# A change to a kernel

A Trainium2 kernel in Tile. Each change is traced through the code before it is run; then its result is given, and at the end why.

## The inputs

From the reference program:

~~~python
D_MODEL = 1024
BATCH = 1
SEQ = 1024
DEPTH = 1
HG_EXPAND = 128
HG_HEADS = D_MODEL // HG_EXPAND
HG_DK = HG_EXPAND
HG_DV = D_MODEL // HG_HEADS
HG_QK = HG_HEADS * HG_DK
HG_WIDTH = HG_HEADS * HG_DV
HG_CHUNK = 64
RET_HEADS = D_MODEL // 256
RET_DK = D_MODEL // RET_HEADS
RET_DV = 2 * RET_DK
RET_QK = RET_HEADS * RET_DK
RET_WIDTH = RET_HEADS * RET_DV
RET_CHUNK = 128
ROPE_BASE = 10000.0
D_FF = 4 * D_MODEL
DEEPNORM_ALPHA = (2 * DEPTH) ** 0.25
DEEPNORM_BETA = (8 * DEPTH) ** -0.25
LN_EPS = 1e-5
HEAD_NORM_EPS = 1e-6
ADA_SCALE = 0.1
IN_SIZES = (HG_QK, HG_QK, HG_WIDTH, HG_WIDTH,
            RET_QK, RET_QK, RET_WIDTH, RET_WIDTH,
            D_MODEL, D_MODEL)
IN_WIDTH = sum(IN_SIZES)
kernel_name = "hgrn2_retention_gated_hybrid_deepnorm_adaln"
_drawn_inputs = setup_inputs
def setup_inputs(seed: int = 0) -> dict:
    key = jax.random.key(seed)
    ks = jax.random.split(key, 20)
    f32 = jnp.float32
    def nrm(k, shape, scale):
        return jax.random.normal(k, shape, f32) * scale
    x = nrm(ks[0], (BATCH, SEQ, D_MODEL), 1.0)
    c = nrm(ks[1], (BATCH, D_MODEL), 1.0)
    positions = jnp.broadcast_to(jnp.arange(SEQ, dtype=jnp.int32), (BATCH, SEQ))
    lb_logits = nrm(ks[2], (DEPTH, HG_QK), 0.5)
    w_ada = nrm(ks[3], (DEPTH, D_MODEL, 6 * D_MODEL), ADA_SCALE * D_MODEL ** -0.5)
    b_ada = nrm(ks[4], (DEPTH, 6 * D_MODEL), 0.01)
    w_in = nrm(ks[5], (DEPTH, D_MODEL, IN_WIDTH), D_MODEL ** -0.5)
    w_pa = nrm(ks[6], (DEPTH, HG_WIDTH, D_MODEL), HG_WIDTH ** -0.5)
    w_pb = nrm(ks[7], (DEPTH, RET_WIDTH, D_MODEL), RET_WIDTH ** -0.5)
    w_o = nrm(ks[8], (DEPTH, D_MODEL, D_MODEL), DEEPNORM_BETA * D_MODEL ** -0.5)
    ln1_g = 1.0 + nrm(ks[9], (DEPTH, D_MODEL), 0.02)
    ln1_b = nrm(ks[10], (DEPTH, D_MODEL), 0.02)
    w_up = nrm(ks[11], (DEPTH, D_MODEL, D_FF), D_MODEL ** -0.5)
    b_up = nrm(ks[12], (DEPTH, D_FF), 0.02)
    w_down = nrm(ks[13], (DEPTH, D_FF, D_MODEL), DEEPNORM_BETA * D_FF ** -0.5)
    b_down = nrm(ks[14], (DEPTH, D_MODEL), 0.02)
    ln2_g = 1.0 + nrm(ks[15], (DEPTH, D_MODEL), 0.02)
    ln2_b = nrm(ks[16], (DEPTH, D_MODEL), 0.02)
    return {"x": x, "c": c, "positions": positions, "lb_logits": lb_logits,
            "w_ada": w_ada, "b_ada": b_ada, "w_in": w_in, "w_pa": w_pa, "w_pb": w_pb,
            "w_o": w_o, "ln1_g": ln1_g, "ln1_b": ln1_b, "w_up": w_up, "b_up": b_up,
            "w_down": w_down, "b_down": b_down, "ln2_g": ln2_g, "ln2_b": ln2_b}
def setup_inputs(seed=0):
    import zlib
    import numpy as np
    out = dict(_drawn_inputs(seed))
    spreads = {}
    factors = {'b_ada': 4.632,
     'ln1_g': 2.721,
     'ln1_b': 2.771,
     'b_up': 4.681,
     'b_down': 18.06,
     'ln2_g': 8.215,
     'ln2_b': 8.181}
    for name, (base, spread) in spreads.items():
        noise = np.random.default_rng([zlib.crc32(name.encode()), seed]).standard_normal(out[name].shape)
        drawn = base * np.exp(spread * noise) if base else spread * noise
        out[name] = __import__('jax').numpy.asarray(drawn.astype(out[name].dtype))
    for name, factor in factors.items():
        out[name] = (out[name] * factor).astype(out[name].dtype)
    return out
~~~

## The kernel

This version passes the check below. Parts that the changes do not touch are left out, as marked.

~~~python
import math
from contextlib import ExitStack
from itertools import chain
import numpy as np
import concourse.bass as bass
import concourse.tile as tile
from concourse import mybir
F32 = mybir.dt.float32
F32R = mybir.dt.float32r
I32 = mybir.dt.int32
U8 = mybir.dt.uint8
AF = mybir.ActivationFunctionType
# ... lines 13 to 15 left out
P = 128
T = 1024
D = 1024
KT = D // P
HH = 8
RH = 4
DFF = 4 * D
# ... lines 23 to 28 left out
C_GA, C_GB = 10240, 11264
B_ADA, B_C, B_G1, B_B1, B_UP, B_LB = 0, 48, 56, 64, 72, 104
N_ROWS = 112
S_SHIFT1, S_SCALE1, S_GATE1, S_SHIFT2, S_SCALE2, S_GATE2 = range(6)
K_ID, K_CAUSAL, K_THETA, K_VSC, K_OSC = 0, 128, 256, 257, 289
N_CONST = 321
DOWN_TAIL = 6
N_LARGE = 14
H_SIZES = (2, 8, 32)
# ... lines 38 to 44 stand in the diff
    j = np.arange(P)[:, None]
    i = np.arange(P)[None, :]
    c[:, K_CAUSAL:K_CAUSAL + P] = (i >= j).astype(np.float32)
    lin = np.arange(P, dtype=np.float32) * np.float32(1.0 / (P - 1))
    lin[-1] = 1.0
    c[:, K_THETA] = (10000.0 ** (-lin.astype(np.float64))).astype(np.float32)
    lg = np.log1p(-np.exp2(np.float32(-5.0) - np.arange(RH, dtype=np.float32))).astype(np.float32)
    for h in range(RH):
        for n in range(T // P):
# ... lines 54 to 60 left out
    for n, s in enumerate(H_SIZES):
        o = P + 64 + 192 * n
        half, quad = j // s % 4, j // (4 * s) == r // (2 * s)
        m[:, o:o + 64] = (half == r // s % 2 * 2) & quad
        m[:, o + 64:o + 128] = (half == 1) & quad
        m[:, o + 128:o + 192] = (half == 0) & quad
    return c, m
def weave(a, b, na, nb):
    da = db = False
    ia = ib = 0
    while not (da and db):
        if not da and (db or ia * nb <= ib * na):
            ia += 1
            da = next(a, a) is a
        elif not db:
            ib += 1
            db = next(b, b) is b
def drain(g):
    for _ in g:
        pass
# ... lines 81 to 84 left out
    def tile(self, shape, dtype=F32, **kw):
        n, size = math.prod(shape[1:]), 1 if dtype == U8 else 4
        full = -(-n * size // LINE) * LINE // size
        if full == n:
            return self.pool.tile(list(shape), dtype, **kw)
        t = self.pool.tile([shape[0], full], dtype, **kw)[:, :n]
        return t if len(shape) == 2 else t.rearrange("p (a b) -> p a b", a=shape[1])
class Trunk:
# ... lines 93 to 97 left out
    def later(self, steps, fn):
        self.pend.append([steps, fn])
    def tick(self, flush=False):
        for p in self.pend:
            p[0] -= 1
        while self.pend and (flush or self.pend[0][0] <= 0):
            self.pend.pop(0)[1]()
    def uid(self, s):
        self.n += 1
        return f"{s}_{self.n}"
    def pool(self, name, side=None, stack=None, **kw):
        p = (stack or self.ctx).enter_context(self.tc.tile_pool(name=name, bufs=1, side=side, **kw))
        return p if kw else Pool(p)
    def ps(self, tag, shape=(P, 512)):
        bufs = {"d": 3, "a": 2, "b": 1, "c": 2}[tag]
        t = self.psum.tile([P, 512], F32, tag="ps_" + tag, bufs=bufs, name=self.uid("ps" + tag))
        return t[:shape[0], :shape[1]]
    def ut(self, dt=F32R, k=4):
        t = self.up.tile([P, 2048], dt, tag="U", bufs=N_LARGE, name=self.uid("U"))
        return t.rearrange("p (k t) -> p k t", k=k)
    def ublk(self, k, half):
        hi, lo = self.cb[("B11", "B12", "B21", "B22")[2 * (k // 4) + half]]
        return hi[:, k % 4], lo[:, k % 4]
    def split(self, hi, lo, src):
        self.nc.scalar.activation(hi, src, AF.Copy)
        self.nc.vector.tensor_tensor(lo, src, hi.bitcast(F32), op=ALU.subtract)
    def mm3(self, out, wh, wl, uh, ul, start, stop, more=False):
        mm = self.nc.tensor.matmul
        r = mm(out, wh, uh, start=start, stop=False, skip_group_check=more)
        mm(out, wh, ul, start=False, stop=False, skip_group_check=more)
        return r, mm(out, wl, uh, start=False, stop=stop, skip_group_check=more)
    def pieces(self, w, r0, c0):
        return [w[r0 + 512 * i:r0 + 512 * i + 512, c0:c0 + 256].rearrange("(k p) c -> p k c", p=P) for i in (0, 1)]
    def spec_T(self, w, r0, c0, key, place=("w", "w")):
        tiles = []
        for t in (0, 1):
            ops = []
            for i in (0, 1):
                src = (lambda a, t=t: a[:, :, t * P:(t + 1) * P])
# ... lines 137 to 142 left out
    def spec_1(self, ap, key, place="w"):
        return [ap], [(key, place, [((lambda d, a=ap: d if len(a.shape) == 2 else d.rearrange("p (k c) -> p k c", k=a.shape[1])), 0, (lambda a: a))])]
    def in_turn(self, a, b):
        (pa, ta), (pb, tb) = a, b
        tb = [(key, place, [(d, i + len(pa), s) for d, i, s in ops]) for key, place, ops in tb]
        return pa + pb, [ta[0], tb[0], ta[1], tb[1]]
    def specs_S(self, groups):
        V = self.nc.vector
        out, blocks = [], []
        for w, c0, key, inter in groups:
# ... lines 153 to 167 left out
        for g, (w, c0, key, inter) in enumerate(groups):
            tiles = [(key + ("A12",), "s", blocks[0]["A12"])] if g == 0 else []
# ... lines 170 to 179 left out
        V = self.nc.vector
# ... lines 181 to 235 left out
        t = self.wr.tile([P, 1024], F32, tag="raw", bufs=4, name=self.uid("raw"))
# ... lines 237 to 264 left out
                hi = self.wp.tile([P, 1024], F32R, tag="wh", bufs=3, name=self.uid("wh"))
                lo = self.wp.tile([P, 1024], F32R, tag="wl", bufs=3, name=self.uid("wl"))
# ... lines 267 to 270 left out
    def W(self, key, k=8, ahead=2):
        assert self.w_tiles[self.w_next][1] == key, (self.w_tiles[self.w_next][1], key)
        place = self.w_tiles[self.w_next][2]
        self._split_to(self.w_next + 1 + ahead)
        r = self.w_done.pop(self.w_next)
        self.w_next += 1
        if place in ("raw", "s"):
            return r
        hi, lo = r
        v = (lambda x: x.rearrange("p (k c) -> p k c", k=k))
        return v(hi), v(lo)
    def dense_T(self, wh, wl, half, rhs=None, tag="d"):
        rhs = rhs or self.ublk
        pd = self.ps(tag)
# ... lines 285 to 289 left out
        hi, lo = self.ut(), self.ut()
# ... lines 291 to 295 left out
        V = self.nc.vector
# ... lines 297 to 315 left out
        wh, wl = self.W(key + (name,), ahead=4)
# ... lines 317 to 326 left out
        V = self.nc.vector
        Z = self.ps("c")
        self.product(Z, groups[0][0], "A12", "B21", True)
        for g, (key, use) in enumerate(groups):
# ... lines 331 to 356 left out
        V = self.nc.vector
        Y, X = [self.ps(c) for c in "aacc"], [self.ps(c) for c in "dddb"]
        z, x2, p5 = [], [], []
        def add(bank, kept, t, c):
            V.tensor_tensor(kept, bank, kept, op=ALU.add)
            put(t, c, kept)
        for name, cb, banks, first in (("A12", "B21", Y, True), ("A11", "B11", X, True), ("S1", "T1", Y, True),
                                       ("S2", "T2", X, False), ("S4", "B22", Y, False), ("S3", "T3", X, False),
                                       ("A22", "T4", X, False)):
# ... lines 366 to 414 left out
        sg = self.small[:, 24:32]
        nc.scalar.activation(sg, c, AF.Sigmoid)
        self.cond = self.small[:, 32:40]
        nc.vector.tensor_tensor(self.cond, c, sg, op=ALU.mult)
# ... lines 419 to 445 left out
    def ada_cols(self, acc, sec, k0, nk, plus, pa):
        nc = self.nc
        for j in range(nk):
            nc.tensor.matmul(pa[:, j:j + 1], acc[:, j * P:(j + 1) * P], self.ones, start=True, stop=True)
        c0 = sec * 8 + k0
        nc.vector.scalar_tensor_tensor(self.mod[:, c0:c0 + nk], pa, plus, self.cols[:, B_ADA + c0:B_ADA + c0 + nk],
                                       op0=ALU.add, op1=ALU.add)
    def start(self):
        nc, i = self.nc, self.i
        st = self.st
        wa = i["w_ada"]
        x = i["x"]
        blocks = ("B11", "B12", "B21", "B22")
# ... lines 459 to 488 left out
            accs = [st.tile([P, nk * P], F32, tag="acc", bufs=4, name=self.uid("acc")) for _ in ws]
# ... lines 490 to 515 left out
        banks = [[self.ps("d"), self.ps("d")], [self.ps("d"), self.ps("a")], [self.ps("a"), self.ps("b")]]
# ... lines 517 to 533 left out
        for j, ((wh, wl), bk) in enumerate(zip(wt, banks)):
# ... lines 535 to 540 left out
    def start_end(self, banks, combos):
# ... lines 542 to 549 left out
                sg = self.wp.tile([P, 512], F32, tag="gate", bufs=2, name=self.uid("gate"))
                nc.scalar.activation(sg, banks[m][hf], AF.Sigmoid)
                nc.gpsimd.dma_start(self.gb_d[m][:, hf * 512:hf * 512 + 512], sg)
        drain(combos)
# ... lines 554 to 597 left out
        wh, wl = self.W((what, p, hd))
# ... lines 599 to 603 left out
        for hf in (0, 1):
# ... lines 605 to 613 left out
                sg = self.hp.tile([P, 512], F32, tag="sg", bufs=2, name=self.uid("sg"))
# ... lines 615 to 623 left out
    def h_rec(self, p, hd):
# ... lines 625 to 629 left out
        V = nc.vector
# ... lines 631 to 644 left out
        X = self.hX
# ... lines 646 to 652 left out
        for ln, sz in enumerate(H_SIZES):
# ... lines 654 to 657 left out
            D2 = self.hp.tile([P, 2 * B], F32, tag=f"D{2 * ln + 1}", bufs=1, name=self.uid("D"))
            D4 = self.hp.tile([P, B], F32, tag=f"D{2 * ln + 2}", bufs=1, name=self.uid("D"))
# ... lines 660 to 666 left out
            for bk in range(4):
                pa = self.ps("a", (P, 384))
                for c in (0, 1):
                    n = 2 * bk + c
                    mv = X[:, :, n * P:(n + 1) * P].rearrange("p w (b r) -> p b w r", r=4 * sz)[:, :, :, sz:]
# ... lines 672 to 688 left out
        for hf in (0, 1):
            g = self.hp.tile([P, 512], F32, tag="g", bufs=3, name=self.uid("g"))
            nc.sync.dma_start(g, self.hg_d[h][:, hf * 512:hf * 512 + 512])
            pb = self.ps("b")
            for c in range(4):
                cs = slice(hf * 512 + c * P, hf * 512 + c * P + P)
# ... lines 695 to 698 left out
            for c in range(4):
                n = 4 * hf + c
                cs = slice(n * P, n * P + P)
                vn = v[:, n, hd * P:(hd + 1) * P]
                po = self.ps("c", (P, P))
# ... lines 704 to 710 left out
                    ns = self.hp.tile([P, P], F32, tag="st", bufs=2, name=self.uid("st"))
# ... lines 712 to 717 left out
            sq = self.hp.tile([P, 512], F32, tag="ot", bufs=2, name=self.uid("sq")).rearrange("p (c e) -> p c e", c=4)
            nc.scalar.activation(sq, ob, AF.Square)
            ms = self.hp.tile([P, 4], F32, tag="ms", bufs=2, name=self.uid("ms"))
# ... lines 721 to 727 left out
    def h_out(self, h, hf, ob, g):
        nc = self.nc
        pb = self.ps("b")
        for c in range(4):
            nc.tensor.transpose(pb[:, c * P:(c + 1) * P], ob[:, c, :], self.ident)
        ot = self.hp.tile([P, 512], F32, tag="ot", bufs=2, name=self.uid("ot"))
        nc.vector.tensor_tensor(ot, pb, g, op=ALU.mult)
        nc.gpsimd.dma_start(self.oh_d[h][:, hf * 512:hf * 512 + 512], ot)
    def h_head_rec(self, h):
        for _ in self.h_rec(h // 2, h % 2):
            self.tick()
            yield
        while h == HH - 1 and self.pend:
            self.tick()
            yield
    def gate_proj(self, what, dst, ms):
        nc = self.nc
        for m in ms:
            wh, wl = self.W((what, m // 2, m % 2))
            for hf in (0, 1):
                pd = self.dense_T(wh, wl, hf)
                sg = self.wp.tile([P, 512], F32, tag="gate", bufs=2, name=self.uid("gate"))
                nc.scalar.activation(sg, pd, AF.Sigmoid)
                nc.gpsimd.dma_start(dst[m][:, hf * 512:hf * 512 + 512], sg)
                yield
    def h_merge(self):
        nc = self.nc
        o = []
        for e in range(KT):
            t = self.wr.tile([P, 1024], F32, tag="raw", bufs=4, name=self.uid("ohr"))
            nc.sync.dma_start(t, self.oh_d[e])
            o.append(self.ut(k=2))
            self.split(o[e][:, 0], o[e][:, 1], t)
        yield
        rhs = lambda k, half: (o[k][:, 0, half * 512:half * 512 + 512], o[k][:, 1, half * 512:half * 512 + 512])
        for m in range(KT):
# ... lines 764 to 770 stand in the diff
                nc.gpsimd.dma_start(self.y1_d[m][:, sl], sg)
                yield
    def rotary(self):
        nc = self.nc
        V = nc.vector
        MAG = 12582912.0
        TWO_PI = 2.0 * math.pi
        def parts(v, bits):
# ... lines 779 to 788 left out
        p2 = parts(TWO_PI, (9, 9, 11, None))
        c16 = math.remainder(65536.0, TWO_PI)
        q16 = parts(abs(c16), (8, 8, None))
        sgn = 1.0 if c16 > 0 else -1.0
        W = 256
# ... lines 794 to 798 left out
        for s in range(T // W):
            cs = slice(s * W, (s + 1) * W)
            pi = self.rp.tile([P, W], I32, tag="rot_i", bufs=1, name=self.uid("rot"))
            nc.sync.dma_start(pi, self.i["positions"][0:1, cs].to_broadcast([P, W]))
            a, m, y, n = (self.rp.tile([P, W], F32, tag="rot_" + c, bufs=1, name=self.uid("rot")) for c in "amyn")
# ... lines 804 to 813 left out
            V.scalar_tensor_tensor(a, m, sgn * q16[2], a, op0=ALU.mult, op1=ALU.add)
            reduce(a, n)
            V.tensor_scalar(a, a, 3.1415925, -3.1415925, op0=ALU.min, op1=ALU.max)
            nc.scalar.activation(self.sin[:, cs], a, AF.Sin)
            nc.scalar.activation(y, a, AF.Sin, scale=0.5)
            V.tensor_tensor(y, y, y, op=ALU.mult)
# ... lines 820 to 826 stand in the diff
        q, k = (self.ut(F32, 2) for _ in (0, 1))
        for t, src in ((k, self.rk_d), (q, self.rq_d)):
            nc.sync.dma_start(t, src[h].rearrange("(e p) t -> p e t", p=P))
        nh, nl = self.ut(), self.ut()
        st["q"], st["kn"], st["s"] = q, [], []
        for hf in (0, 1):
            for n in (2 * hf, 2 * hf + 1):
                pb = self.ps("a")
                for c in (0, 1):
                    for e in (0, 1):
                        cc = 2 * n + c
                        nc.tensor.transpose(pb[:, c * 256 + e * P:c * 256 + (e + 1) * P], k[:, e, cc * P:(cc + 1) * P], self.ident)
                self.split(nh[:, n], nl[:, n], pb)
                st["kn"].append(tuple(a[:, n].rearrange("p (c d) -> p c d", c=2) for a in (nh, nl)))
            self.r_scores(h, hf, q, k)
            yield
    def r_scores(self, h, hf, q, k):
        nc = self.nc
        pa = self.ps("a")
        prev = None
        for c in range(4):
            ts = slice(hf * 512 + c * P, hf * 512 + (c + 1) * P)
# ... lines 849 to 856 left out
        sh, sl = self.rt("sh", (P, 4, P), 2, F32R), self.rt("sl", (P, 4, P), 2, F32R)
        self.split(sh, sl, sf)
        self.rst[h]["s"].append((sh, sl))
    def behind(self, a, b):
        self.tc.add_manual_dep(a.ins, b.ins.name, mybir.DependencyInfo(mybir.DependencyClass.NoSync, mybir.DependencyReason.DATA),
                               reason="accumulation groups of one bank in turn")
    def r_v(self, h, n):
# ... lines 864 to 866 left out
        hi, lo = self.rt("vh", (P, 512), 2, F32R), self.rt("vl", (P, 512), 2, F32R)
        sc = self.cst[:, K_VSC + h * 8 + n:K_VSC + h * 8 + n + 1]
        nc.scalar.activation(hi, v, AF.Copy, scale=sc)
        nc.vector.scalar_tensor_tensor(lo, v, sc, hi.bitcast(F32), op0=ALU.mult, op1=ALU.subtract)
        return hi, lo
    def r_head(self, h):
        nc, V = self.nc, self.nc.vector
        mm = nc.tensor.matmul
        v = self.r_v(h, 0)
        yield from self.r_qk(h)
        st = self.rst[h]
        of = [a[:, n] for a in (self.ut(F32), self.ut(F32)) for n in range(4)]
        G = [self.ps("c"), self.ps("c")]
        gs = None
        for n in range(8):
            vh, vl = v
            hf, c = n // 4, n % 4
            if n < 7:
                v = self.r_v(h, n + 1)
                ns = []
                kh, kl = st["kn"][n // 2]
                for e in (0, 1):
                    es = slice(e * P, (e + 1) * P)
                    for i, (l, r) in enumerate(((kh, vh), (kl, vh), (kh, vl))):
                        mm(G[e], l[:, n % 2, es], r, start=n == 0 and i == 0, stop=i == 2, skip_group_check=n > 0)
                    ns.append(self.rt("g", (P, 512), 4))
                    nc.scalar.activation(ns[e], G[e], AF.Copy)
            po = self.ps("b")
            sh, sl = st["s"][hf]
            self.mm3(po, sh[:, c, :], sl[:, c, :], vh, vl, True, n == 0)
            if n > 0:
                for e in (0, 1):
                    mm(po, st["q"][:, e, n * P:(n + 1) * P], gs[e], start=False, stop=e == 1)
# ... lines 900 to 906 stand in the diff
            yield
    def r_norm(self, h, n, of):
        nc, V = self.nc, self.nc.vector
        stat = self.rt("stat", (P, 16), 2)
        b6, mv, rs = stat[:, 0:6], stat[:, 8:10], stat[:, 12:13]
        V.bn_stats(b6, of)
        V.bn_aggr(mv, b6)
# ... lines 914 to 927 stand in the diff
        acc = self.rp.tile([P, 256], F32, tag="adacc", bufs=2, name=self.uid("acc"))
# ... lines 929 to 937 stand in the diff
        nc.tensor.matmul(pr, self.ones, acc, start=True, stop=True)
        br = self.rp.tile([1, 256], F32, tag="brow", bufs=2, name=self.uid("brow"))
# ... lines 940 to 980 stand in the diff
        return t
    def norm_stats(self, stat):
        nc, V = self.nc, self.nc.vector
        mv, rs = stat[:, 16:18], stat[:, 20:21]
        V.bn_aggr(mv, stat[:, 0:12].rearrange("p (c s) -> p c s", c=2))
# ... lines 986 to 992 stand in the diff
        g1 = self.row(op, self.g_d[S_GATE1], "g1")
        xts = []
        def x_rows(t):
            xts.append(self.wr.tile([P, D], F32, tag="raw", bufs=4, name=self.uid("xt")))
            nc.sync.dma_start(xts[t], i["x"][t * P:(t + 1) * P, :])
        x_rows(0)
        x_rows(1)
        def coefs():
            AB = op.tile([P, 16], F32, name="u2AB")
            A, B = AB[:, 0:8], AB[:, 8:16]
            V.tensor_tensor(A, self.cols[:, B_G1:B_G1 + 8], s2, op=ALU.mult)
            V.tensor_tensor(B, self.cols[:, B_B1:B_B1 + 8], s2, op=ALU.mult)
            V.tensor_tensor(B, B, h2, op=ALU.add)
# ... lines 1006 to 1008 left out
            for j in range(2):
                js = slice(j * 512, j * 512 + 512)
                tt = op.tile([P, D], F32, tag="zp", bufs=1, name=self.uid("rb"))
                t0, t1 = tt[:, :512], tt[:, 512:]
                nc.sync.dma_start(t0, self.g_d[S_GATE2][:, js].to_broadcast([P, 512]))
                nc.sync.dma_start(t1, i["b_down"][:, js].to_broadcast([P, 512]))
                V.tensor_tensor(t0, t0, t1, op=ALU.mult)
                V.scalar_tensor_tensor(RB[:, js], RB[:, js], ALPHA, t0, op0=ALU.mult, op1=ALU.add)
            return A, B, RA, RB
        def y_parts(t):
            yh = self.wp.tile([P, 8, P], F32R, tag="wh", bufs=3, name=self.uid("yh"))
# ... lines 1020 to 1038 stand in the diff
                V.scalar_tensor_tensor(z[:, cs], xt[:, cs], ALPHA, z[:, cs], op0=ALU.mult, op1=ALU.add)
                V.bn_stats(stat[:, 6 * ch:6 * ch + 6], z[:, cs])
            mv, rs = self.norm_stats(stat)
            nm = stat[:, 24:25]
            V.scalar_tensor_tensor(nm, mv[:, 0:1], -1.0, rs, op0=ALU.mult, op1=ALU.mult)
            nc.scalar.activation(z, z, AF.Identity, scale=rs, bias=nm)
            if t < 6:
                x_rows(t + 2)
            self.tick()
            if t == 0:
                cf = coefs()
            self.later(1, lambda t=t, z=z: self.out_second(t, z, *cf))
            if t == 6:
                self._split_to(self.w_next + 1)
        self.tick(True)
        drain(self.u2)
    def out_second(self, t, z, A, B, RA, RB):
        nc, V = self.nc, self.nc.vector
        hf, tl = t // 4, t % 4
        ts = slice(tl * P, (tl + 1) * P)
        if tl == 0:
            for q in (0, 1):
                self.u2f[f"B{q + 1}{hf + 1}"] = self.ut(F32)
        for q in (0, 1):
            pt = self.ps("a")
            for k in range(4):
                nc.tensor.transpose(pt[:, k * P:(k + 1) * P], z[:, (4 * q + k) * P:(4 * q + k + 1) * P], self.ident)
            for k in range(4):
                kk = 4 * q + k
# ... lines 1068 to 1070 left out
        V.tensor_tensor(zp, z, RA, op=ALU.mult)
        V.tensor_tensor(zp, zp, RB, op=ALU.add)
# ... lines 1073 to 1083 left out
    def use_square(self, j, tile, last):
        V = self.nc.vector
        h = {}
        def use(m, half, src, bank):
# ... lines 1088 to 1097 left out
                h["S3"] = tile()
                V.tensor_tensor(h["S3"], h[(0, 0)], t, op=ALU.subtract)
                self.keep_h(j, "S3", h["S3"])
            elif name == "L22":
                s1, s2 = h[(1, 0)], tile()
# ... lines 1103 to 1109 left out
                V.tensor_tensor(s4, h[(0, 1)], h["S2"], op=ALU.subtract)
                self.keep_h(j, "S4", s4)
        return use
    def up_plain(self):
        wt = [self.W(("up", 0, t)) for t in (0, 1)]
        places = iter("rrrgggr")
        tile = lambda: (self.tp.tile([P, 512], F32, tag="relu", bufs=3, name=self.uid("relu")) if next(places) == "r" else
                        self.wp.tile([P, 512], F32, tag="gate", bufs=2, name=self.uid("relu")))
        use = self.use_square(0, tile, (1, 1))
        for half in (0, 1):
            for m in (0, 1):
                use(m, half, self.dense_T(*wt[m], half), True)
    def down_seven(self):
        nc, V, i = self.nc, self.nc.vector, self.i
        fp = self.fp
        banks = {"Y": [self.ps(c) for c in "aacc"], "X": [self.ps(c) for c in "dddb"]}
        J = FT // 2
        stages = ((("L12", "R21", "Y", True), ("L11", "R11", "X", True)),
# ... lines 1128 to 1130 left out
        seq = [(s, j, p) for s, st in enumerate(stages) for j in range(J) for p in range(len(st))]
        t2 = [self.ut(F32) for _ in range(J // 4)]
        T2 = [t2[j // 4][:, j % 4] for j in range(J)]
        loaded, parts, raws = {}, {}, {}
# ... lines 1135 to 1138 left out
        def prepare(n):
            s, j, p = seq[n]
            left, right = stages[s][p][:2]
            if n + 3 < len(seq) and n + 3 not in loaded:
                load(n + 3)
            if p == 0 and s < 3:
                raws[j] = self.W(("dn", s, j))
            r = raws.get(j)
            tmp = lambda: self.hp.tile([P, 512], F32, tag="tf", bufs=2, name=self.uid("tf"))
            if right == "R21":
                src = r[0][:, 1]
            elif right == "R11":
                src = r[0][:, 0]
            elif right == "T1":
                src = self.t1 = tmp()
                V.tensor_tensor(src, r[0][:, 512:], r[0][:, :512], op=ALU.subtract)
            elif right == "T2":
                src = T2[j]
                V.tensor_tensor(src, r[1], self.t1, op=ALU.subtract)
            elif right == "R22":
                src = r[0][:, 1]
            elif right == "T3":
                src = tmp()
                V.tensor_tensor(src, r[0][:, 1], r[0][:, 0], op=ALU.subtract)
                V.tensor_tensor(T2[j], r[1], T2[j], op=ALU.subtract)
            else:
                src = T2[j]
            u = self.ut()
            self.split(u[:, 0], u[:, 1], loaded.pop(n))
            self.split(u[:, 2], u[:, 3], src)
            parts[n] = u
        def multiply(n, tts, last):
            s, j, p = seq[n]
            bank, first = stages[s][p][2:]
            u = parts[n]
            for tt in tts:
                ts = slice(tt * P, tt * P + P)
                self.mm3(banks[bank][tt], u[:, 0, ts], u[:, 1, ts], u[:, 2], u[:, 3], first and j == 0, j == J - 1,
                         more=not first)
        rows = [fp.tile([P, D], F32, name=f"row{t}") for t in range(8)]
        stats = fp.tile([P, 8, 32], F32, name="stats")
        lo, up = slice(0, 512), slice(512, 1024)
        consts = {}
        def first_part(t, cs, bank=None):
# ... lines 1183 to 1188 left out
        def second_part(t):
            mv, rs = self.norm_stats(stats[:, t])
# ... lines 1191 to 1197 left out
        def add(bank, t, cs):
            V.tensor_tensor(rows[t][:, cs], rows[t][:, cs], bank, op=ALU.add)
# ... lines 1200 to 1204 left out
        later = []
        for n, (s, j, p) in enumerate(seq):
# ... lines 1207 to 1224 left out
            for tt in range(4):
                X, Y = banks["X"][tt], banks["Y"][tt]
# ... lines 1227 to 1243 left out
def build(ctx, tc, ins, out):
    k = Trunk(ctx, tc, ins, out)
    k.pool("edge", "right").pool.tile([P, 24], F32, name="edge")
    k.up = k.pool("u", "left")
    k.cp = k.pool("const", "left")
    k.wr = k.pool("raw", "left")
# ... lines 1250 to 1253 left out
    k.or_d, k.rg_d = dt("or_d", RH, 512), dt("rg_d", RH, 512)
# ... lines 1255 to 1257 left out
    k.ga_d, k.gb_d, k.y1_d = dt("ga_d", KT), dt("gb_d", KT), dt("y1_d", KT)
# ... lines 1259 to 1261 left out
    k.z2_d = [k.dp.tile([P, D], F32, name=f"z2_d{t}") for t in range(8)]
    k.g_d = {s: k.dp.tile([1, D], F32, name=f"g_d{s}") for s in (S_GATE1, S_GATE2)}
    w_in = ins["w_in"]
# ... lines 1265 to 1268 left out
    for h in range(RH):
        for j in (0, 1):
            light.append((("rg", h, j), C_RG + 512 * h + 256 * j,
                          k.use_gate(lambda m, h=h, j=j: k.rg_d[h][(2 * j + m) * P:(2 * j + m + 1) * P], True)))
# ... lines 1273 to 1275 left out
    del light[8:]
    for h in range(RH):
        kept.append((("rq", h), C_RQ + 256 * h, k.use_turned(k.rq_d[h])))
        kept.append(light.pop(0))
        kept.append((("rk", h), C_RK + 256 * h, k.use_turned(k.rk_d[h])))
        kept.append(light.pop(0))
    first = [k.spec_T(w_in, 0, C_GB + 256 * m, ("gb", m)) for m in (0, 1)]
    plain = []
    for p in range(4):
        q = k.spec_T(w_in, 0, C_HQ + 256 * p, ("hq", p), ("w" if p else "U", "w"))
        f = k.spec_T(w_in, 0, C_HF + 256 * p, ("hf", p))
# ... lines 1287 to 1315 stand in the diff
                   1: [wd[256 * j:256 * j + P, :], wd[256 * j + P:256 * j + 256, up]],
                   2: [two(j, up), wd[256 * j + P:256 * j + 256, lo]]}[st]
            rest.append((pcs, [(("dn", st, j), "raw", None)]))
    wide = [(("hi",), C_HI, k.put_rows(k.hi_d, 0)), (("rv", 0), C_RV, k.put_rows(k.rv_d, 0)),
            (("rv", 1), C_RV + D, k.put_rows(k.rv_d, D))]
    sevens = []
    for key, c0, _ in wide:
        sevens += k.specs_N7(w_in, c0, key)
    sevens += k.specs_S([(w_in, c0, key, key[0] in ("rq", "rk")) for key, c0, _ in kept])
    k.build_stream([first, sevens, plain, rest], {("hq", 0, 0): 1})
    with ExitStack() as sb:
        with ExitStack() as sx:
            k.wp = k.pool("w0", "left", sx)
            with ExitStack() as s:
                k.st = k.pool("start", "right", s)
                begun = k.start()
            k.sp = k.pool("s", "right", sb)
# ... lines 1333 to 1335 left out
        with ExitStack() as se:
            k.ev = k.pool("ev", "left", se)
            k.rp = k.pool("rot", "left", se)
            k.e_bufs = 12
            k.cos = k.rp.tile([P, T], F32, name="cos")
            k.sin = k.rp.tile([P, T], F32, name="sin")
            weave(chain(*(k.natural(key, put) for key, _, put in wide)), k.rotary(), 84, 4)
            drain(k.seven([(key, use) for key, _, use in kept]))
    k.hst = {}
    sw = ExitStack()
    k.wp = k.pool("w", "left", sw)
    k.w_phase = 2
    with ExitStack() as s:
        k.hp = k.pool("h", "right", s)
        drain(k.reload())
        X = k.ut(F32)
        k.hS = [X[:, j].rearrange("p (c i) -> p c i", c=4) for j in range(4)]
        for t in k.hS:
            tc.nc.gpsimd.memset(t, 0.0)
        k.hX = k.ut(F32, 2)
        k.hq = [k.up.tile([P, 2048], F32, tag="U", bufs=N_LARGE, name=f"hq{j}")[:, :1536].rearrange("p (w b) -> p w b", w=3)
                for j in (0, 1)]
        k.hv = [k.ut(F32, 8) for _ in (0, 1)]
        drain(k.h_dense(0))
        gb = k.gate_proj("gb", k.gb_d, range(4, KT))
        for h in range(HH):
            if h + 1 < HH:
                weave(k.h_dense(h + 1), k.h_head_rec(h), 4, 18)
# ... lines 1364 to 1401 stand in the diff
        k.s_bufs = 4
        with ExitStack() as s:
            k.tp = k.pool("tf", "right", s)
            drain(k.second_parts(1))
            k.up_plain()
            drain(k.combos(k.u2f, k.tp))
        sw.close()
        k.hp = k.pool("hparts", "left")
        with ExitStack() as se:
            k.ev = k.pool("ev2", "left", se)
            k.e_bufs = 14
            drain(k.seven(ups))
    k.fp = k.pool("ffn", "left")
    k.down_seven()
_INS = ["x", "c", "positions", "lb_logits", "w_ada", "b_ada", "w_in", "w_pa", "w_pb", "w_o", "ln1_g", "ln1_b",
        "w_up", "b_up", "w_down", "b_down", "ln2_g", "ln2_b"]
def kernel(**inputs):
# ... lines 1419 to 1422 left out
    def put(name, a):
        a = np.ascontiguousarray(a)
        arrays[f"in_{name}"] = a
        aps[name] = nc.dram_tensor(f"in_{name}", a.shape, mybir.dt.from_np(a.dtype), kind="ExternalInput").ap()
# ... lines 1427 to 1440 left out
~~~

## The check

Each version is built for the chip and then run in the instruction-level simulator with its race detector on. The run must end, and the outputs must be finite and agree with the reference within bounds. A version can fail by a data race, a semaphore race, a deadlock, NaN or inf, wrong values, a read of memory that it has not written, or a refusal by the build. The simulator fills memory that was never written with NaN and refuses most reads of bytes that still belong to an earlier tile. Tile gives a tile its slot at its first write; tiles of one tag take their slots in the order in which the code first writes them, while other ready work may be reordered; a deadlock over slots is found when the kernel is built.

## Change 1, to the kernel above

~~~diff
--- before.py
+++ after.py
@@ -38,7 +38,8 @@
 N_MASK = P + 64 + 3 * 192
 N_MASK8 = P + 64 + 3 * 384
 ADA_ORDER = [(s, g) for s in (S_GATE2, S_GATE1, S_SCALE2, S_SHIFT2) for g in range(4)]
-H_DEFER = (3, 8)
+H_DEFER = (5, 8)
+PA_STEPS = [5 + (32 * i + 7) // 15 for i in range(16)]
 def constants():
     c = np.zeros((P, N_CONST), np.float32)
     c[:, K_ID:K_ID + P] = np.eye(P, dtype=np.float32)
@@ -764,7 +765,7 @@
             wh, wl = self.W(("pa", m // 2, m % 2))
             for hf in (0, 1):
                 sl = slice(hf * 512, hf * 512 + 512)
-                sg = self.rt("sga", (P, 512), 2)
+                sg = self.wp.tile([P, 512], F32, tag="gate", bufs=2, name=self.uid("sga"))
                 nc.sync.dma_start(sg, self.ga_d[m][:, sl])
                 pd = self.dense_T(wh, wl, hf, rhs)
                 nc.vector.tensor_tensor(sg, pd, sg, op=ALU.mult)
@@ -820,7 +821,8 @@
             V.tensor_scalar(self.cos[:, cs], y, -2.0, 1.0, op0=ALU.mult, op1=ALU.add)
             yield
     def rt(self, tag, shape, bufs, dt=F32):
-        return self.rp.tile(list(shape), dt, tag="r_" + tag, bufs=bufs, name=self.uid(tag))
+        pool = self.ra if tag in ("ot", "rg", "stat") else self.rp
+        return pool.tile(list(shape), dt, tag="r_" + tag, bufs=bufs, name=self.uid(tag))
     def r_qk(self, h):
         nc = self.nc
         st = self.rst[h] = {}
@@ -900,7 +902,7 @@
             gs = ns
             nc.scalar.activation(of[n], po, AF.Copy, scale=self.cst[:, K_OSC + h * 8 + n:K_OSC + h * 8 + n + 1])
             self.r_norm(h, n, of[n])
-            if n % 2 == 1:
+            if n % 2 == 0:
                 sec, g = ADA_ORDER[4 * h + n // 2]
                 self.ada_group(sec, g)
             self.tick()
@@ -914,14 +916,16 @@
         V.tensor_scalar(rs, mv[:, 1:2], HEAD_EPS, None, op0=ALU.add)
         nc.gpsimd.tensor_tensor(rs, rs, self.mhalf[:, :1], op=ALU.pow)
         V.tensor_scalar(of, of, mv[:, 0:1], rs, op0=ALU.subtract, op1=ALU.mult)
-        self.later(4, lambda: self.r_out(h, n, of))
-    def r_out(self, h, n, of):
+        rg = self.rt("rg", (P, 4, P), 2)
+        nc.sync.dma_start(rg, self.rg_d[h].rearrange("(e p) t -> p e t", p=P)[:, :, n * P:(n + 1) * P])
+        self.later(4, lambda: self.r_out(h, n, of, rg))
+    def r_out(self, h, n, of, rg):
         nc = self.nc
         pb = self.ps("a")
         for e in range(4):
             nc.tensor.transpose(pb[:, e * P:(e + 1) * P], of[:, e * P:(e + 1) * P], self.ident)
         ot = self.rt("ot", (P, 4, P), 2)
-        nc.scalar.activation(ot, pb.rearrange("p (e t) -> p e t", e=4), AF.Copy)
+        nc.vector.tensor_tensor(ot, pb.rearrange("p (e t) -> p e t", e=4), rg, op=ALU.mult)
         nc.gpsimd.dma_start(self.or_d[h].rearrange("(e p) t -> p e t", p=P)[:, :, n * P:(n + 1) * P], ot)
     def ada_group(self, sec, g):
         raws = self.W(("ada", sec, g))
@@ -929,9 +933,9 @@
         for k in range(KT):
             self.ada_step(acc, raws[k // 4][:, k % 4, :], k, k == 0)
         if sec in (S_SHIFT2, S_SCALE2):
-            self.later(3, lambda: self.ada_cols(acc, sec, 2 * g, 2, 1.0 if sec == S_SCALE2 else 0.0, self.ps("a", (P, 2))))
+            self.later(2, lambda: self.ada_cols(acc, sec, 2 * g, 2, 1.0 if sec == S_SCALE2 else 0.0, self.ps("a", (P, 2))))
         else:
-            self.later(3, lambda: self.ada_row(acc, sec, g))
+            self.later(2, lambda: self.ada_row(acc, sec, g))
     def ada_row(self, acc, sec, g):
         nc = self.nc
         pr = self.ps("a", (1, 256))
@@ -940,41 +944,131 @@
         nc.sync.dma_start(br, self.i["b_ada"][0:1, sec * D + 256 * g:sec * D + 256 * g + 256])
         nc.vector.scalar_tensor_tensor(br, pr, 1.0, br, op0=ALU.add, op1=ALU.add)
         nc.gpsimd.dma_start(self.g_d[sec][0:1, 256 * g:256 * g + 256], br)
-    def r_merge_gate(self, h, e):
-        nc = self.nc
-        on, rg = (self.wr.tile([P, T], F32, tag="raw", bufs=4, name=self.uid(c)) for c in ("onr", "rgr"))
-        nc.sync.dma_start(on, self.or_d[h][e * P:(e + 1) * P, :])
-        nc.sync.dma_start(rg, self.rg_d[h][e * P:(e + 1) * P, :])
-        o = self.ut(k=2)
-        for hf in (0, 1):
-            sl = slice(hf * 512, hf * 512 + 512)
-            nc.vector.tensor_tensor(on[:, sl], on[:, sl], rg[:, sl], op=ALU.mult)
-            self.split(o[:, 0, sl], o[:, 1, sl], on[:, sl])
-        return o[:, 0], o[:, 1]
-    def r_merge_acc(self, h, mp, os, halves, key, ahead):
+    def o_load(self, h, half):
+        t = self.o[(h, half)] = self.ut(F32)
+        self.nc.sync.dma_start(t, self.or_d[h].rearrange("(e p) t -> p e t", p=P)[:, :, half * 512:half * 512 + 512])
+    def merge_gate(self, q, half, c, src):
+        m, sl = 4 * q + c, slice(half * 512, half * 512 + 512)
+        ya = self.y[q, half][:, c]
+        gb = self.wp.tile([P, 512], F32, tag="gate", bufs=2, name=self.uid("gbr"))
+        self.nc.sync.dma_start(gb, self.gb_d[m][:, sl])
+        y1 = self.yp.tile([P, 512], F32, tag="y1r", bufs=2, name=self.uid("y1r"))
+        self.nc.sync.dma_start(y1, self.y1_d[m][:, sl])
+        self.nc.vector.tensor_tensor(ya, src, gb, op=ALU.mult)
+        self.nc.gpsimd.tensor_tensor(ya, ya, y1, op=ALU.add)
+    def merge_seven(self):
         nc, V = self.nc, self.nc.vector
-        wh, wl = self.W(key, k=4, ahead=ahead)
-        for j in (0, 1):
-            m = 2 * mp + j
-            ms = slice(j * P, (j + 1) * P)
-            for hf in halves:
-                sl = slice(hf * 512, hf * 512 + 512)
-                if h == RH - 1:
-                    gb = self.mp.tile([P, 512], F32, tag="gbr", bufs=2, name=self.uid("gbr"))
-                    nc.sync.dma_start(gb, self.gb_d[m][:, sl])
-                    y1 = self.mp.tile([P, 512], F32, tag="y1r", bufs=2, name=self.uid("y1r"))
-                    nc.sync.dma_start(y1, self.y1_d[m][:, sl])
-                pd = self.ps("d")
-                for e in range(4):
-                    self.mm3(pd, wh[:, e, ms], wl[:, e, ms], os[e][0][:, sl], os[e][1][:, sl], e == 0, e == 3)
-                ya = self.y[hf](m // 4)[:, m % 4]
-                if h == 0:
-                    nc.scalar.activation(ya, pd, AF.Copy)
-                else:
-                    V.tensor_tensor(ya, ya, pd, op=ALU.add)
-                if h == RH - 1:
-                    V.tensor_tensor(ya, ya, gb, op=ALU.mult)
-                    nc.gpsimd.tensor_tensor(ya, ya, y1, op=ALU.add)
+        ADD, SUB = ALU.add, ALU.subtract
+        stages = ((("A11", "B11", "X", True),), (("A12", "B21", "Y", True),),
+                  (("S1", "T1", "Y", True), ("S2", "T2", "X", False)),
+                  (("S4", "B22", "Y", False), ("S3", "T3", "X", False)),
+                  (("A22", "T4", "X", False),))
+        seq = [(s, jj, p) for s, st in enumerate(stages) for jj in range(4) for p in range(len(st))]
+        banks, parts, raws, s1 = {}, {}, {}, {}
+        self.y = {(q, half): self.ut(F32) for q, half in ((0, 1), (1, 0), (0, 0), (1, 1))}
+        S2 = []
+        def B(name, jj):
+            kh, half = int(name[1]) - 1, 2 - int(name[2])
+            return self.o[(2 * kh + jj // 2, half)][:, jj % 2 * 2:jj % 2 * 2 + 2]
+        def s2(jj):
+            return S2[jj // 2][:, jj % 2 * 2:jj % 2 * 2 + 2]
+        def prepare(n):
+            s, jj, p = seq[n]
+            left, right = stages[s][p][:2]
+            if p == 0:
+                raws[jj] = self.W(("pb", s, jj), ahead=2)
+            r = raws[jj]
+            tmp = lambda: self.mp.tile([P, 2, 512], F32, tag="s1", bufs=2, name=self.uid("s1"))
+            if left == "S1":
+                src = s1[jj] = tmp()
+                V.tensor_tensor(src, r[0], r[1], op=ADD)
+            elif left == "S2":
+                if jj % 2 == 0:
+                    S2.append(self.ut(F32))
+                src = s2(jj)
+                V.tensor_tensor(src, s1[jj], r[2], op=SUB)
+            elif left == "S4":
+                src = s2(jj)
+                V.tensor_tensor(src, r[0], src, op=SUB)
+            elif left == "S3":
+                src = tmp()
+                V.tensor_tensor(src, r[1], r[2], op=SUB)
+            else:
+                src = r[0]
+            wh, wl = (self.wp.tile([P, 2, 512], F32R, tag=t, bufs=3, name=self.uid(t)) for t in ("wh", "wl"))
+            self.split(wh, wl, src)
+            u = self.mp.tile([P, 4, 512], F32R, tag="mv", bufs=3, name=self.uid("mv"))
+            src = B({"T1": "B11", "T2": "B11", "T3": "B12", "T4": "B21"}.get(right, right), jj)
+            self.split(u[:, 0:2], u[:, 2:4], src)
+            if right == "B11":
+                V.tensor_tensor(src, B("B12", jj), src, op=SUB)
+            elif right == "B21":
+                V.tensor_tensor(B("B12", jj), B("B22", jj), B("B12", jj), op=SUB)
+            elif right == "T1":
+                V.tensor_tensor(src, B("B22", jj), src, op=SUB)
+            elif right == "T2" and jj < 2:
+                V.tensor_tensor(B("B21", jj), B("B21", jj), src, op=SUB)
+            elif right == "T3" and jj < 2:
+                V.tensor_tensor(B("B21", jj + 2), B("B21", jj + 2), B("B11", jj + 2), op=SUB)
+            parts[n] = wh, wl, u
+        def multiply(n):
+            s, jj, p = seq[n]
+            bank, first = stages[s][p][2:]
+            if bank not in banks:
+                banks[bank] = [self.ps(c) for c in {"X": "dddb", "Y": "aacc"}[bank]]
+            elif first and jj == 0:
+                banks[bank] = [self.ps(c) for c in "aacc"]
+            wh, wl, u = parts.pop(n)
+            for j in (0, 1):
+                for c in range(4):
+                    cs = slice(c * P, c * P + P)
+                    self.mm3(banks[bank][c], wh[:, j, cs], wl[:, j, cs], u[:, j], u[:, 2 + j],
+                             first and jj == 0 and j == 0, jj == 3 and j == 1, more=not first)
+        def copy(q, half, bank):
+            for c in range(4):
+                nc.scalar.activation(self.y[q, half][:, c], banks[bank][c], AF.Copy)
+        def add(q, half, bank):
+            for c in range(4):
+                ya = self.y[q, half][:, c]
+                V.tensor_tensor(ya, ya, banks[bank][c], op=ADD)
+        gates = []
+        prepare(0)
+        prepare(1)
+        for n, (s, jj, p) in enumerate(seq):
+            if n + 2 < len(seq):
+                prepare(n + 2)
+            if n == 1:
+                self.o_load(3, 1)
+            multiply(n)
+            if s == 0:
+                self.tick()
+                self.tick()
+            wo = {22: (0,), 23: (1,), 24: (2, 3), 25: (4, 5), 26: (6, 7)}.get(n, ())
+            for kk in wo:
+                self.wo.append(self.W(("wo", kk), k=1, ahead=0))
+            for g in gates[:2]:
+                self.merge_gate(*g, self.y[g[:2]][:, g[2]])
+            del gates[:2]
+            if jj < 3:
+                continue
+            bank = stages[s][p][2]
+            if (s, p) == (0, 0):
+                copy(0, 1, bank)
+                self.tick(True)
+            elif (s, p) == (1, 0):
+                add(0, 1, bank)
+                gates += [(0, 1, c) for c in range(4)]
+            elif (s, p) == (2, 0):
+                copy(1, 0, bank)
+            elif (s, p) == (2, 1):
+                copy(0, 0, bank)
+            elif (s, p) == (3, 0):
+                add(0, 0, bank)
+                gates += [(0, 0, c) for c in range(4)]
+            elif (s, p) == (3, 1):
+                add(1, 0, bank)
+                gates += [(1, 0, c) for c in range(4)]
+        return lambda: [self.merge_gate(1, 1, c, banks["X"][c]) for c in range(4)]
     def row(self, pool, ap, tag):
         t = pool.tile([P, D], F32, tag=tag, bufs=1, name=self.uid(tag))
         self.nc.sync.dma_start(t, ap.to_broadcast([P, D]))
@@ -986,7 +1080,7 @@
         V.tensor_scalar(rs, mv[:, 1:2], LN_EPS, None, op0=ALU.add)
         nc.gpsimd.tensor_tensor(rs, rs, self.mhalf[:, :1], op=ALU.pow)
         return mv, rs
-    def out_proj(self):
+    def out_proj(self, first):
         nc, V, i = self.nc, self.nc.vector, self.i
         op = self.op
         s2, h2 = self.mod[:, S_SCALE2 * 8:S_SCALE2 * 8 + 8], self.mod[:, S_SHIFT2 * 8:S_SHIFT2 * 8 + 8]
@@ -1020,19 +1114,21 @@
             yl = self.wp.tile([P, 8, P], F32R, tag="wl", bufs=3, name=self.uid("yl"))
             for q in (0, 1):
                 ks = slice(4 * q, 4 * q + 4)
-                self.split(yh[:, ks], yl[:, ks], self.y[t // 4](q)[:, :, t % 4 * P:t % 4 * P + P])
+                self.split(yh[:, ks], yl[:, ks], self.y[q, t // 4][:, :, t % 4 * P:t % 4 * P + P])
             return yh, yl
-        ys = y_parts(0)
+        ys = [y_parts(0)]
+        first()
+        ys.append(y_parts(1))
         for t in range(8):
-            yh, yl = ys
-            if t < 7:
-                ys = y_parts(t + 1)
+            yh, yl = ys.pop(0)
+            if t < 6:
+                ys.append(y_parts(t + 2))
             xt = xts[t]
             z = op.tile([P, D], F32, tag="z", bufs=2, name=self.uid("z"))
             stat = op.tile([P, 32], F32, tag="stat", bufs=2, name=self.uid("stat"))
             for ch in (0, 1):
                 cs = slice(ch * 512, ch * 512 + 512)
-                po = self.ps("d")
+                po = self.ps("d" if t else "c")
                 for k in range(KT):
                     self.mm3(po, yh[:, k], yl[:, k], self.wo[k][0][:, 0, cs], self.wo[k][1][:, 0, cs], k == 0, k == KT - 1)
                 V.tensor_tensor(z[:, cs], po, g1[:, cs], op=ALU.mult)
@@ -1287,29 +1383,29 @@
         plain.append(k.in_turn(q, f))
     for m in (2, 3):
         plain.append(k.spec_T(w_in, 0, C_GB + 256 * m, ("gb", m)))
-    for n in range(16):
-        s, g = ADA_ORDER[n]
-        c0 = s * D + 256 * g
-        pcs = [ins["w_ada"][512 * i:512 * i + 512, c0:c0 + 256].rearrange("(k p) c -> p k c", p=P) for i in (0, 1)]
-        plain.append((pcs, [(("ada", s, g), "raw", None)]))
-        if n % 2 == 1:
-            m = n // 2
+    for n in range(10 * RH):
+        if n % 10 in (2, 4, 6, 8):
+            s, g = ADA_ORDER[n // 10 * 4 + n % 10 // 2 - 1]
+            c0 = s * D + 256 * g
+            pcs = [ins["w_ada"][512 * i:512 * i + 512, c0:c0 + 256].rearrange("(k p) c -> p k c", p=P) for i in (0, 1)]
+            plain.append((pcs, [(("ada", s, g), "raw", None)]))
+        if n in PA_STEPS[::2]:
+            m = PA_STEPS.index(n) // 2
             pcs, tiles = k.spec_T(ins["w_pa"], 0, 256 * (m // 2), ("pa", m // 2))
             plain.append((pcs, tiles[:1]) if m % 2 == 0 else ("again", tiles[1]))
-    for h in range(RH):
-        for hv in (0, 1) if h == RH - 1 else (0,):
-            for mp in range(4):
-                w = ins["w_pb"][512 * h:512 * h + 512, 256 * mp:256 * mp + 256].rearrange("(k p) c -> p k c", p=P)
-                plain.append(k.spec_1(w, ("pb", h, mp, hv)))
-                if h == RH - 1:
-                    kk = 4 * hv + mp
-                    plain.append(k.spec_1(ins["w_o"][kk * P:(kk + 1) * P, :], ("wo", kk), "U"))
+    lo, up = slice(0, 512), slice(512, 1024)
+    pb = lambda i, jj, cs: ins["w_pb"][1024 * i + 256 * jj:1024 * i + 256 * jj + 256, cs].rearrange("(k p) c -> p k c", p=P)
+    wo = lambda kk: k.spec_1(ins["w_o"][kk * P:(kk + 1) * P, :], ("wo", kk), "U")
+    for st, blocks in enumerate((((0, lo),), ((1, lo),), ((0, up), (1, up), (0, lo)), ((1, lo), (0, lo), (0, up)), ((1, up),))):
+        for jj in range(4):
+            plain.append(([pb(i, jj, cs) for i, cs in blocks], [(("pb", st, jj), "raw", None)]))
+            if st == 4:
+                plain += [wo(kk) for kk in ((0,), (1,), (2, 3), (4, 5, 6, 7))[jj]]
     plain.append(k.spec_T(ins["w_up"], 0, 0, ("up", 0)))
     ups = [(("up", j), k.use_square(j, k.et, (1, 0))) for j in range(1, 16)]
     rest = k.specs_S([(ins["w_up"], 256 * key[1], key, False) for key, _ in ups])
     wd = ins["w_down"]
     two = lambda j, cs: wd[256 * j:256 * j + 256, cs].rearrange("(k p) c -> p k c", p=P)
-    lo, up = slice(0, 512), slice(512, 1024)
     for st in range(3):
         for j in range(FT // 2):
             pcs = {0: [two(j, lo)],
@@ -1364,38 +1460,33 @@
             else:
                 weave((next(gb) for _ in range(4)), k.h_head_rec(h), 4, 30)
     k.rst = {}
-    with ExitStack() as s:
-        k.rp = k.pool("r", "right", s)
-        drain(gb)
-        merge, heads = k.h_merge(), chain(*(k.r_head(h) for h in range(RH)))
-        next(merge)
-        for n in range(10 * RH):
-            next(heads)
-            if n % 10 in (5, 7, 9) or n % 10 == 3 and n > 10:
-                next(merge)
-        drain(merge)
-        drain(heads)
-        k.tick(True)
-    k.wo = []
-    with ExitStack() as sy:
-        k.yp = k.pool("y", "right", sy)
-        y0 = [k.ut(F32) for _ in (0, 1)]
-        y1 = k.yp.tile([P, 8, 512], F32, name="y1")
-        k.y = [lambda q: y0[q], lambda q: y1[:, 4 * q:4 * q + 4]]
+    k.o, k.wo, k.u2f = {}, [], {}
+    with ExitStack() as sr:
+        k.ra = k.pool("ra", "right", sr)
+        with ExitStack() as s:
+            k.rp = k.pool("r", "right", s)
+            merge, heads = k.h_merge(), chain(*(k.r_head(h) for h in range(RH)))
+            weave(gb, (next(heads) for _ in (0, 1)), 4, 2)
+            next(merge)
+            for n in range(2, 10 * RH):
+                next(heads)
+                if n in PA_STEPS:
+                    next(merge)
+                if n == 10 * RH - 2:
+                    drain(merge)
+                    for half in (1, 0):
+                        k.o_load(0, half)
+                        k.o_load(1, half)
+            drain(heads)
+        for h, half in ((2, 1), (2, 0), (3, 0)):
+            k.o_load(h, half)
+        k.yp = k.pool("y", "right", sr)
         with ExitStack() as s:
             k.mp = k.pool("m", "right", s)
-            for h in range(RH):
-                os = [k.r_merge_gate(h, e) for e in range(4)]
-                for hv in ((0,), (1,)) if h == RH - 1 else ((0, 1),):
-                    for mp in range(4):
-                        final = hv == (1,) and mp == 3
-                        k.r_merge_acc(h, mp, os, hv, ("pb", h, mp, hv[0]), 0 if final else 2)
-                        if h == RH - 1:
-                            k.wo.append(k.W(("wo", 4 * hv[0] + mp), k=1, ahead=0 if final else 2))
-        k.u2f = {}
+            first = k.merge_seven()
         with ExitStack() as s:
             k.op = k.pool("op", "right", s)
-            k.out_proj()
+            k.out_proj(first)
     with ExitStack() as sh:
         k.w_phase = 3
         k.sp = k.pool("s2", "right", sh)
~~~

### Trace

1. Hunks in order.
 - `H_DEFER`, `PA_STEPS`: step numbers.
 - `h_merge`: `sg` moves from `r_sga` to the `gate` tag of `wp`.
 - `rt`: tags `ot`, `rg`, `stat` come from pool `ra`.
 - `r_head`: `ada_group` moves to even `n`.
 - `r_norm`/`r_out`: gate tile `rg` is loaded at norm time and multiplied in `r_out`, so `or_d` now holds the gated result.
 - `ada_group`: `later(3)` becomes `later(2)`.
 - `r_merge_gate`, `r_merge_acc` are removed; `o_load`, `merge_gate`, `merge_seven` are added (U slots, tags `s1`, `mv`, `y1r`, PSUM tags a, b, c, d).
 - `out_proj(first)`: two `y_parts` ahead, `po` of `t == 0` from tag c.
 - Stream: ada and pa entries by step, pb blocks as raw pieces, wo entries in stage 4.
 - Driver: the `k.tick(True)` after `drain(heads)` is gone; `o_load` calls are placed at step 38, after the heads, and inside `merge_seven`.

2. `PA_STEPS`. i=0 gives 5 + 7//15 = 5; i=1 gives 5 + 39//15 = 7; i=15 gives 5 + 487//15 = 37. That is 16 strictly rising values, one per `(m, hf)`. `PA_STEPS[::2]` is where `W(("pa", ...))` is called. In the stream at equal n the ada entry precedes pa, and the driver calls `next(heads)` before `next(merge)`. Ada steps: head yields 0, 1 belong to `r_qk`, yield 2+n is chunk n, so even chunks give 2, 4, 6, 8, matching `n % 10 in (2, 4, 6, 8)`. The group index `n // 10 * 4 + n % 10 // 2 - 1` equals `4 * h + n // 2`. The orders agree.

3. `r_out` operands: `pb` is one PSUM input, `rg` is SBUF, `ot` is SBUF, on the Vector engine. Legal, since only one tensor input is from PSUM. `rg` with 2 buffers is written at chunk n but read three chunks later. Does that deadlock? Chunk n+2's `rg` DMA needs chunk n's `rg` released by `r_out(n)`, traced at chunk n+3. Whether `r_out(n)` needs a later sync load is examined in step 4.

4. `r_out(n)` needs `of`, its own `rg`, `ident`, a bank of tag a and `ot`. `of` comes from the chunk's own work. The loads behind `rg(n+2)` on sync include `v`, ada and pa raws and `ga`, some of them needed by Vector work traced before `r_out(n)`, such as `ada_step`. The scheduler may place ready work first, and each tag keeps only its own order. The printed lines show no closed cycle, though queue placement is not printed, so a small doubt stays.

5. Algebra of `merge_seven`. `B` maps B11 to half 1 and B12 to half 0. Stage pieces: stage 2 `r` = A21, A22, A11, so S1 = A21+A22 and S2 = S1−A11. Stage 3 `r` = A12, A11, A21, so S4 = A12−S2 and S3 = A11−A21. In place: after stage 0 the B11 slot holds T1 = B12−B11; after stage 1 the B12 slot holds T3 = B22−B12; after the T1 product the B11 slot holds T2 = B22−T1; B21 becomes B21−T2, for jj 0, 1 at T2 and for jj 2, 3 at T3. X = P1, P1+P6, then +P7, then +A22·(B21−T2), which is C21. Y = P2, then fresh P5, then P5+P3. `y[0,1]`=P1+P2, `y[0,0]`=P1+P6+P5+P3, `y[1,0]`=P5+P1+P6+P7. All four blocks are right.

6. U slots in `merge_seven`: 8 `o` tiles + 4 `y` + 2 `S2` = 14 = `N_LARGE`. The wo splits come at n≥22, when `S2` has had its last read (S4, jj=3, sequence index 22, prepared at n=20). That fits.

7. PSUM tags: X takes d, d, d, b; Y takes a, a, c, c twice. Y's first set is read by `add(0, 1, ...)` at n=7, before the second set at n=8. `po` for `t == 0` uses c while X's d banks still await `first()`, which is traced before t=0. Fine.

8. The removed `k.tick(True)` after the heads: which `r_out` are still pending? In chunk n, `self.later(4, ...)` is followed by one `self.tick()`. So `r_out(n)` has 3 left after chunk n, 2 after n+1, 1 after n+2, and runs in chunk n+3's tick. At the end of head 3: r_out(5) has 1, r_out(6) has 2, ada(6) has 0 but sits behind r_out(6), r_out(7) has 3. `r_qk` and the visible `h_merge` lines do not tick.

9. Loads after the heads: `(2, 1)`, `(2, 0)` read head 2, whose outputs all ran by head 3's chunk 2. `(3, 0)` reads columns 0:512, chunks 0 to 3; r_out(3) ran at chunk 6. Those at step 38 read heads 0 and 1. All are written.

10. `o_load(3, 1)` reads `or_d[3][..., 512:1024]`, chunks 4 to 7. Loop trip n=0: `prepare(2)`, `multiply(0)`, tick: r_out(5) reaches 0 and runs, r_out(6) at 1, r_out(7) at 2. Second tick: r_out(6) and ada(6) run, r_out(7) at 1. Trip n=1: `prepare(3)`, then `if n == 1: self.o_load(3, 1)`, then `multiply(1)`, and only then `self.tick()`, which brings r_out(7) to 0 and emits its DMA into columns 896:1024.

11. Could another line write those bytes earlier? `or_d[3]` is written only in `r_out`, at `n * P:(n + 1) * P`; for 896:1024 only n=7. `prepare` has no tick in its printed lines, and `self.tick(True)` is at n=3, after the load. The hidden `_split_to` lines are not printed. Dependencies follow program order: the traced load has no earlier writer for these 128 columns, and r_out(7) becomes a write after read, ordered behind it. Hence it is not an unordered race; the load takes DRAM bytes never written, certain on every schedule.

12. Consequence: `self.o[(3, 1)]`, all four e rows, columns 384:512 hold the NaN fill. The first use is `split` for B21 jj=2 at sequence index 6. The NaN would spread into X and Y banks, but the unwritten read precedes it.

13. Weighing. The certain fault is the DRAM read of chunk 7's columns one tick too early. The queue doubt of step 4 is only possible. The forecast is a read of never-written memory at `o_load(3, 1)`, with NaN as its downstream form.

Verdict before the run: it reads memory that it has not written, or goes out of bounds (chance of passing: 6 in 100).

### Result

The version produced NaN or inf.

~~~text
NonfiniteError: or_d3_92 has 65536 nan elements, 25%
~~~

## Trying a fix

Steps 10 to 12 already found this. `or_d3_92` is `or_d[3]`; the 65536 NaN elements are 512 rows by the 128 columns 896:1024 of chunk 7, and 25% is their share of the 512 by 512 block that `self.o_load(3, 1)` reads before `r_out` of chunk 7 is traced.

~~~diff
--- before.py
+++ after.py
@@ -1038,5 +1038,5 @@
             if n + 2 < len(seq):
                 prepare(n + 2)
-            if n == 1:
+            if n == 2:
                 self.o_load(3, 1)
             multiply(n)
~~~

The first tick of trip 1 traces chunk 7's `r_out`, so a load at trip 2 depends on all four writes. Its first reader, `prepare(6)`, is traced in trip 4, and the order of first writes of the U tiles stays. No space is added. A risk remains: `ada_cols` for chunk 6 still reads an `adacc` tile after pool `r` has closed, which this build accepted but a later check may not. Chance of passing: 85 in 100.

The patched version passed the check.

The run confirms the trip-2 load: `or_d3` is complete when read, and the late `adacc` read also passed. The patched version was not run on a chip. The patch cures the fault and adds only the dependency the data needs. Nothing of the change is lost; the load is issued one trip later, still two trips before `prepare(6)`. The printed code shows no other place to mend.

## Why change 1 failed

The rule comes from settled program order: a load depends only on the DRAM writes traced before it. The old driver was protected by `k.tick(True)` after `drain(heads)`, which traced every pending `r_out` before the first merge load. The change replaced that flush with counted ticks, so each load is safe only behind the tick that traces its last writer.

On a chip the outputs would be wrong (not run): the code itself orders the load ahead of its writer, so stale DRAM bytes would enter the products.

The trace in hindsight. The cause was reached. The trace forecast an unwritten read, and the check reported it as NaN in the DRAM source of that load. Steps 8, 10 and 11 decided it, and they hold.

One detail of step 6 is false, without effect on the verdict: the splits for wo do not wait for n≥22. At n=20, `prepare(22)` calls `self.W(("pb", 3, 3), ahead=2)`, which through `_split_to(self.w_next + 1 + ahead)` likely reaches the entry for wo 0 already, before the last read of `S2`; the body of `_split_to` is left out. The slot count still fits, because the first `S2` tile had its last read in `prepare(18)`, at n=16.

Step 4 guessed that the raw loads sit on the sync queue, since those lines are left out. Its deadlock doubt is settled for the checker, because the patched version keeps the same two-buffer `rg` and passed.

To carry over. When a load is traced while the writers of its bytes are still deferred by countdown ticks, count the ticks left for the last writer at the exact line of the load, including whether that trip's ticks come before or after it.
